# A change to a kernel

A Trainium2 kernel in Tile. Each change is traced through the code before it is run; then its result is given, and at the end why.

## The inputs

From the reference program:

~~~python
D_MODEL = 1024
BATCH = 1
SEQ = 256
DEPTH = 2
N_A = DEPTH // 2
N_B = DEPTH - N_A
N_DENSE = (DEPTH + 1) // 2
N_MOE = DEPTH // 2
GLA_HEADS = 4
GLA_DK = D_MODEL // 2 // GLA_HEADS
GLA_DV = D_MODEL // GLA_HEADS
GLA_QK = GLA_HEADS * GLA_DK
GLA_V = GLA_HEADS * GLA_DV
GLA_GATE_RANK = 16
GLA_GATE_NORM = 16.0
GLA_CHUNK = 64
GLA_IN = 2 * GLA_QK + GLA_V + GLA_GATE_RANK + GLA_V
SB_HEADS = 8
SB_HEAD_DIM = D_MODEL // SB_HEADS
SB_BLOCK = 128
FFN_DIM = 2816
N_EXPERTS = 8
TOP_K = 2
EXPERT_DIM = 3584
RMS_EPS = 1e-6
HEAD_DIM = 64
A_HEADS = 16
A_WIDTH = A_HEADS * HEAD_DIM
DILATED_PAIRS = ((128, 1), (512, 4), (2048, 16))
B_HEADS = D_MODEL // (2 * HEAD_DIM)
B_QK_WIDTH = 2 * B_HEADS * HEAD_DIM
B_V_DIM = 2 * HEAD_DIM
B_WIDTH = B_HEADS * B_V_DIM
IN_WIDTHS = (A_WIDTH, A_WIDTH, A_WIDTH, A_WIDTH,
             B_QK_WIDTH, B_QK_WIDTH, B_WIDTH, B_WIDTH,
             D_MODEL, D_MODEL)
IN_TOTAL = sum(IN_WIDTHS)
ROPE_THETA = 500000.0
ROPE_DIM = HEAD_DIM // 4
def setup_inputs(seed=0):
    out = dict(first_inputs(seed))
    for name, value in second_inputs(seed + 1).items():
        if name != "x":
            out[name + "_2"] = value
    return out
def setup_inputs(seed=0):
    import zlib
    import numpy as np
    out = dict(_drawn_inputs(seed))
    spreads = {}
    factors = {'norm_w_2': 3.996, 'lambda_k1_2': 3.127, 'subln_w_2': 8.0}
    for name, (base, spread) in spreads.items():
        noise = np.random.default_rng([zlib.crc32(name.encode()), seed]).standard_normal(out[name].shape)
        drawn = base * np.exp(spread * noise) if base else spread * noise
        out[name] = jnp.asarray(drawn.astype(out[name].dtype))
    for name, factor in factors.items():
        out[name] = (out[name] * factor).astype(out[name].dtype)
    return out
~~~

## The kernel

This version passes the check below. Parts that the changes do not touch are left out, as marked.

~~~python
import math
from contextlib import ExitStack
import numpy as np
import concourse.bass as bass
import concourse.tile as tile
from concourse import mybir
F32 = mybir.dt.float32
F32R = mybir.dt.float32r
I32 = mybir.dt.int32
AF = mybir.ActivationFunctionType
ALU = mybir.AluOpType
AX = mybir.AxisListType
P = 128
D = 1024
KT = D // P
S = 256
# ... lines 17 to 23 stand in the diff
NEG = -1e30
LOWEST = -3.0e38
def shape_constants():
    r = np.arange(P)
    a, b = r[:, None], r[None, :]
    same = (a // 64) == (b // 64)
    cols = {}
    cols["ident"] = np.eye(P)
    cols["pos_tri"] = np.where(a < b, 1.0, 0.0)
    cols["iota"] = np.broadcast_to(b, (P, P))
    e = np.arange(NE)
    cols["low"] = np.broadcast_to((e[None, :] < e[:, None]).astype(float).reshape(1, 64), (P, 64))
    cols["gla_tri"] = np.where(same & (a <= b), 1.0 / 16.0, 0.0)
    cols["gla_mask"] = np.where(a <= b, 1.0, 0.0)
    cols["sb_tri"] = np.where(a > b, -1.0, 0.0)
    cols["sb_mask"] = np.where(a < b, 1.0, 0.0)
    def rows(fn):
        out = np.zeros((P, 384))
# ... lines 42 to 44 left out
    def dil(d):
# ... lines 46 to 50 left out
    cols["causal"] = rows(lambda d: np.where(d >= 0, 0.0, NEG))
    inv = (1.0 / (np.float32(500000.0) ** (np.arange(0, 16, 2, dtype=np.float32) / np.float32(16)))).astype(np.float32)
    ang = np.arange(S, dtype=np.float32)[:, None] * inv[None, :]
    cos, sin = np.cos(ang), np.sin(ang)
# ... lines 55 to 60 stand in the diff
        x += v.shape[1]
# ... lines 62 to 68 stand in the diff
LA = 3
RAW = 4
MORE = 6
NFIRST = 3
DELAYS = {"gla": ((1, 3), (1, 3)), "ffn": ((1, 3), (1, 3)), "sb": ((3, 3), (1, 3)), "moe": ((1, 3), (2, 3)),
# ... lines 74 to 79 left out
def whole(ctx, tc, T, out, tap):
    nc = tc.nc
    mm = nc.tensor.matmul
    V, A = nc.vector, nc.scalar
    act = A.activation
    cpool = ctx.enter_context(tc.tile_pool(name="consts", bufs=1))
    ring = ctx.enter_context(tc.tile_pool(name="ring", bufs=1))
    psum = ctx.enter_context(tc.tile_pool(name="psum", bufs=1, space=bass.MemoryType.PSUM))
    ctx.enter_context(tc.manual_schedule())
    ALL = slice(None)
    counter = [0]
    def nm(s):
        counter[0] += 1
        return f"{s}_{counter[0]}"
    def flat(t):
        return t.rearrange("p a b -> p (a b)")
    rings, ring_at, held = {}, {}, {}
    def deal(**kw):
        rings.clear()
        ring_at.clear()
        for k, v in kw.items():
            rings[k] = v
            ring_at[k] = 0
    def bank(which):
        r = rings[which]
        until(lambda: any(b not in held for b in r))
        return take_bank(which)
    def grab(which):
        while all(b in held for b in rings[which]):
            yield
        return take_bank(which)
    def take_bank(which):
        r = rings[which]
        while r[ring_at[which] % len(r)] in held:
            ring_at[which] += 1
        b = r[ring_at[which] % len(r)]
        ring_at[which] += 1
        held[b] = psum.tile([P, 512], F32, tag=f"b{b}", name=nm(f"ps{which}"), bufs=1)
        return held[b]
    def drop(*pss):
        for ps in pss:
            b = [b for b in held if held[b] is ps]
            assert len(b) == 1
            del held[b[0]]
    now = [0]
    procs = []
    def spawn(gen, delay=1):
        procs.append([now[0] + delay, gen])
# ... lines 128 to 133 left out
    def tick():
        now[0] += 1
        for p in list(procs):
            if p[0] <= now[0]:
                try:
                    p[0] = now[0] + (next(p[1]) or 1)
                except StopIteration:
                    procs.remove(p)
    def until(cond):
        for _ in range(10000):
            if cond():
                return
            tick()
        raise RuntimeError("never ready")
# ... lines 148 to 150 left out
    X = cpool.tile([P, 2, D], F32, name="X")
    gains = cpool.tile([P, len(GAINS), KT], F32, name="gains_sb")
    consts = {}
    def load_consts(pool, i, parts=None):
        names = CONST_GROUPS[i]
        c0, c1 = CONST_AT[names[0]][0], CONST_AT[names[-1]][1]
        t = pool.tile([P, c1 - c0], F32, name=f"consts{i}")
        for n in names:
            a, b = CONST_AT[n]
            consts[n] = t[:, a - c0:b - c0]
        cuts = [c0] + (parts or []) + [c1]
        return [(t[:, a - c0:b - c0], T["consts"][:, a:b]) for a, b in zip(cuts, cuts[1:])]
# ... lines 163 to 165 left out
    for half in range(2):
        for tt in range(2):
            hs = slice(half * 512, (half + 1) * 512)
            nc.sync.dma_start(X[:, tt, hs], T["x"][0, tt * P:(tt + 1) * P, hs])
    def C(n):
        return consts[n]
    ident = C("ident")
    ones = cpool.tile([P, P], F32, name="ones")
    nc.gpsimd.memset(ones, 1.0)
    def bc_rows(ap2d, n):
# ... lines 176 to 184 stand in the diff
        add(f"gla_k{j}", w, 0, 8, 512 + j * 256, 256)
        add(f"gla_q{j}", w, 0, 8, j * 256, 256)
    for n, c0 in (("v", 1024), ("r", 2064)):
        for j in range(2):
            for c in range(2):
# ... lines 190 to 198 left out
    add("ffn_d10", T["ffn_w_down"][0], 2560, 2, 0, D)
    for j in range(4):
        for n in "kqv" if j else "kvq":
            add(f"sb_{n}{j}", T["sb_w_q"][0] if n == "q" else T["sb_w_kv"], 0, 8, j * 256 + (D if n == "v" else 0), 256, n != "v")
# ... lines 203 to 219 stand in the diff
    for l in range(2):
        for ns in [SEGS[:NFIRST]] + [[n] for n in SEGS[NFIRST:]]:
            for c in range(2):
                for n in ns:
                    add(f"h{l}_{n}_{c}", T["w_in_2"][l], c * 512, 4, SEG_AT[n[:2]] * D + int(n[2]) * 512, 512)
        for n, ww in (("pa", "w_proj_a_2"), ("pb", "w_proj_b_2")):
            for j in range(2):
                for c in range(2):
                    add(f"h{l}_{n}{j}_{c}", T[ww][l], c * 512, 4, j * 512, 512)
        for c in range(2):
            for j in range(2):
                add(f"h{l}_o{j}_{c}", T["w_out_2"][l], c * 512, 4, j * 512, 512)
# ... lines 232 to 239 stand in the diff
            i = st["dma"]
            src, a, b, _ = plan[order[i]]
            pool_, tag, until_i = slot = free.pop(0)
            if i >= until_i:
# ... lines 244 to 266 stand in the diff
        i = st["hi"]
        his[i] = part_tile("whi", i, LA + 2)
        A.copy(his[i], part_of(i))
        st["hi"] += 1
    def lo_next():
        i = st["lo"]
        los[i] = part_tile("wlo", i, LA + 1)
# ... lines 274 to 292 stand in the diff
        st["pos"] += 1
        return his.pop(i), los.pop(i)
    def mm3(o, a, b, start, stop):
        mm(o, a[0], b[0], start=start, stop=False)
        mm(o, a[0], b[1], start=False, stop=False)
        mm(o, a[1], b[0], start=False, stop=stop)
    def sl(pair, *idx):
        return (pair[0][idx], pair[1][idx])
    def toks(tt):
        return slice(tt * P, (tt + 1) * P)
    def cols(j):
        return slice(j * 512, (j + 1) * 512)
# ... lines 305 to 311 left out
        V.tensor_scalar(t.bitcast(I32), v.bitcast(I32), 1, None, op0=ALU.logical_shift_right)
# ... lines 313 to 323 left out
    def pair_tile(pool, tag, bufs=1):
        return (pool.tile([P, KT, S], F32R, tag=tag + "h", name=nm(tag + "h"), bufs=bufs),
                pool.tile([P, KT, S], F32R, tag=tag + "l", name=nm(tag + "l"), bufs=bufs))
    def turn_half(j, src, dsts, which, gcols, dones, gap=1):
        while sum(b not in held for b in rings[which]) < 2:
            yield
        kps = (2 * j, 2 * j + 1)
        pss = [take_bank(which) for _ in kps]
        for kp, ps in zip(kps, pss):
# ... lines 333 to 337 left out
        for i, ((hi, lo), g) in enumerate(zip(dsts, gcols)):
            while i and len(dones[0]) < 2:
                yield
            for kp, ps in zip(kps, pss):
                ks = (kp * 2, kp * 2 + 1)
# ... lines 343 to 353 left out
    class Norm:
        def __init__(self, pool, dsts, which, gcols, delays, R=False):
# ... lines 356 to 360 left out
            self.rstd = pool.tile([P, 2], F32, tag="rs_y", name=nm("ry"))
            self.ready = False
            self.R = pool.tile([P, S], F32, tag="rfree", name=nm("rfree")) if R else None
        def start(self, j):
            turn, squares = self.delays[j]
# ... lines 366 to 393 left out
    def gain(i):
        return gains[:, i, :]
    def proj_T(name, xT, which):
        pb = bank(which)
        ps = pb.rearrange("p (c t) -> p c t", c=2)
        for c in range(2):
            wt = part(name, c)
# ... lines 401 to 405 left out
    def proj_T_first(names, xTs, which, norm):
        until(lambda: 0 in norm.done)
        pump(st["pos"])
        ws = [part(n, c, ahead=False) for n in names for c in range(2)]
        pss = [bank(which) for _ in ws]
# ... lines 411 to 417 left out
    def proj(segs, xT, which, norm=None, wait=False):
# ... lines 419 to 422 left out
        pss = {}
# ... lines 424 to 441 left out
    def out_proj(prefix, xT, done, which, nxt, rows=None):
        pss = {}
# ... lines 444 to 469 left out
    t_at = [0]
    def T_pair():
        t_at[0] += 1
        return pair_tile(cpool, f"T{t_at[0] % 2}")
    deal(w=[0, 1, 2, 3], m=[4, 5], a=[6, 7], t=[6, 7], n=[4, 5, 6, 7])
    load_more()
    with tc.tile_pool(name="gla", bufs=1) as pool:
# ... lines 477 to 483 left out
        at = pool.tile([P, 4, 2, P], F32, name="at")
# ... lines 485 to 487 left out
        xT = T_pair()
        norm = Norm(cpool, [xT], "n", [gain(G_ATT0)], DELAYS["gla"], R=True)
# ... lines 490 to 499 left out
        for io in [base_consts[1]] + load_consts(pool, 1):
# ... lines 501 to 514 left out
        had = set()
# ... lines 516 to 609 left out
            state = pool.tile([P, 2, 256], F32, tag="st", name=nm("st"), bufs=2)
# ... lines 611 to 655 left out
        rstd = norm.rstd
        for j in range(2):
            def gated(j, tt, ps):
                sg = pool.tile([P, 512], F32, tag="sg", name=nm("sg"), bufs=4)
# ... lines 660 to 670 left out
        xT = T_pair()
        norm = Norm(cpool, [xT], "n", [gain(G_FFN0)], DELAYS["ffn"], R=True)
# ... lines 673 to 678 left out
    more = ctx.enter_context(ExitStack())
    more_pool = more.enter_context(tc.tile_pool(name="more", bufs=1))
    free.extend((more_pool, f"more{i}", past_moe) for i in range(MORE))
    load_more()
    deal(f=[0, 1, 2, 3], d=[0, 1, 2, 3], w=[4, 5, 6, 7], t=[6, 7], n=[4, 5, 6, 7])
    with tc.tile_pool(name="ffn", bufs=1) as pool:
# ... lines 685 to 703 left out
                 pool.tile([P, 2, S], F32R, tag="hl", name=nm("hl"), bufs=2))
# ... lines 705 to 714 left out
        def down(j):
            until(lambda: j in hs_)
            h = hs_.pop(j)
            ws = {}
            steps = [(kk, half) for kk in range(2) for half in range(2)]
            if j == 10:
                ws = {kk: part(f"ffn_d{j}", kk) for kk in range(2)}
                steps = [(kk, half) for half in range(2) for kk in range(2)]
            for kk, half in steps:
                if kk not in ws:
                    ws[kk] = part(f"ffn_d{j}", kk)
                for tt in range(2):
                    if (tt, half) not in acc:
                        acc[tt, half] = bank("d")
                    mm3(acc[tt, half], sl(h, ALL, kk, toks(tt)), sl(ws[kk], ALL, 0, cols(half)), j == 0 and kk == 0, j == 10 and kk == 1)
                if j == 10 and kk == 1:
                    def add_in(half=half):
                        for tt in range(2):
                            V.scalar_tensor_tensor(X[:, tt, cols(half)], acc[tt, half], norm.rstd[:, tt:tt + 1], X[:, tt, cols(half)], ALU.mult, ALU.add)
                            drop(acc[tt, half])
                        nxt.start(half)
                    after(1, add_in)
                tick()
        first = proj_T_first(["ffn_g0", "ffn_u0"], [xT, xT], "f", norm)
# ... lines 739 to 746 left out
        nxt = Norm(cpool, [kvT, aT], "n", [gain(G_KV), gain(G_ATT1)], DELAYS["sb"], R=True)
        down(10)
        norm = nxt
    if tap("ffn", X):
        return
    deal(f=[0, 1, 2, 3], w=[0, 1, 2, 3], z=[4, 5], s=[6], o=[7], t=[6, 7], n=[4, 5, 6, 7])
    with tc.tile_pool(name="sb", bufs=1) as pool:
        for io in load_consts(pool, 2):
# ... lines 755 to 759 left out
        rstd = norm.rstd
# ... lines 761 to 764 left out
            V.tensor_mul(diag(t), diag(t), C("sb_mask").unsqueeze(1).to_broadcast([P, 2, P]))
        def stick(h, q, k, v):
# ... lines 767 to 790 left out
            wt = pool.tile([P, 384], F32, tag="wt", name=nm("wt"), bufs=3)
# ... lines 792 to 856 left out
                valued.add(j)
            after(1, ev)
        xT = T_pair()
        norm = Norm(cpool, [xT], "n", [gain(G_FFN1)], DELAYS["moe"])
# ... lines 861 to 867 stand in the diff
        sel = pool.tile([P, 2, NE], F32, name="sel")
        pos = pool.tile([P, 2, NE], F32, name="pos")
# ... lines 870 to 877 stand in the diff
                for i in range(2):
                    e = 2 * pr + i
                    V.tensor_scalar(pick[:, tt, i, :], C("iota"), pos[:, tt, e:e + 1], sel[:, tt, e:e + 1], op0=ALU.is_equal, op1=ALU.mult)
        def route():
            lp = yield from grab("y")
            for k in range(KT):
                while k // 4 not in norm.done:
                    yield
# ... lines 886 to 892 stand in the diff
            yield
# ... lines 894 to 900 stand in the diff
                V.tensor_tensor(eq[:, tt], other[tt], mine[tt], ALU.is_equal)
            for tt in range(2):
                V.tensor_tensor(gt[:, tt], other[tt], mine[tt], ALU.is_gt)
            V.tensor_mul(eq, eq, C("low").rearrange("p (a b) -> p a b", a=NE).unsqueeze(1).to_broadcast([P, 2, NE, NE]))
# ... lines 905 to 916 left out
            for tt in range(2):
                V.tensor_scalar(lg[:, tt, :], lg[:, tt, :], rstd[:, tt:tt + 1], None, op0=ALU.mult)
            for j in range(2):
                for tt in range(2):
                    act(xs[0][:, tt, cols(j)], X[:, tt, cols(j)], AF.Copy, scale=rstd[:, tt:tt + 1])
# ... lines 922 to 928 stand in the diff
                    V.scalar_tensor_tensor(xs[1][:, tt, cols(j)], X[:, tt, cols(j)], rstd[:, tt:tt + 1], xs[0][:, tt, cols(j)], ALU.mult, ALU.subtract)
                if j == 0:
                    top = pool.tile([P, 2], F32, name="top")
                    V.tensor_reduce(top, lg, AX.X, ALU.max)
# ... lines 933 to 939 left out
            yield 2
            V.tensor_mul(gates_, gates_, sel)
            gsum = pool.tile([P, 2], F32, name="gsum")
            V.tensor_reduce(gsum, gates_, AX.X, ALU.add)
# ... lines 944 to 966 stand in the diff
                if last:
                    evac(*last)
# ... lines 969 to 1112 stand in the diff
                return ps
            def raw_weights(shape):
# ... lines 1115 to 1121 stand in the diff
            x2, y = xy[:, 0, :].rearrange("p (k t) -> p k t", k=KT), xy[:, 1, :]
            for k in range(KT):
                ps = bank("t")
                for i in range(4):
# ... lines 1126 to 1132 stand in the diff
                    for c in range(2):
                        wf = raw_weights([P, 4, 512])
                        nc.sync.dma_start(wf, chunk(T[ww][0, e], c * 512, 4, g * 512, 512))
# ... lines 1136 to 1148 stand in the diff
                    nc.sync.dma_start(wf, chunk(T["moe_w_down"][0, e], g * 512 + c * 256, 2, 0, D))
# ... lines 1150 to 1162 stand in the diff
                    ps = bank("t")
                    mm(ps, p2T[:, toks(tt)], y[:, cols(half)], start=True, stop=True)
                    V.scalar_tensor_tensor(X[:, tt, cols(half)], ps, gates_[:, tt, e:e + 1], X[:, tt, cols(half)], ALU.mult, ALU.add)
        fgains = []
        def spread_gain():
            fgain = pool.tile([P, D], F32, tag="xs_hi", name="fgain")
            fgains.append(fgain)
            row = pool.tile([1, D], F32, tag="xs_lo", name="fgain_row")
# ... lines 1171 to 1208 stand in the diff
        V.tensor_mul(fg, gain(G_FIN), gain(G_N20))
        class TwoNorms(Norm):
            def squares(self, j):
                if j == 0:
# ... lines 1213 to 1236 left out
                self.ready = True
                while len(self.done) < 2:
                    yield
                for tt in range(2):
# ... lines 1241 to 1249 stand in the diff
    deal(n=[6, 7, 4, 5, 3], w=[0, 1, 2], w0=[0, 1, 2, 3, 4, 5], w4=[0, 1, 2, 3], c=[3, 4], o=[5], t=[6, 7])
    with tc.tile_pool(name="hyb", bufs=1) as pool:
        lvec = pool.tile([P, 4, 2, 64], F32, name="lvec")
        subln = pool.tile([P, 2, P], F32, name="subln")
# ... lines 1254 to 1277 left out
        def rope_T(src, dst, key, ready):
            x = src.rearrange("p t (h d) -> p t h d", h=8)
            cs = C("cos").rearrange("p (t d) -> p t d", t=2).unsqueeze(2).to_broadcast([P, 2, 8, 16])
# ... lines 1281 to 1336 left out
        for l in range(2):
            hT = norm.dsts[0]
            rq = pool.tile([P, 2], F32, tag="rq", name=nm("rq"))
            ya = pool.tile([P, 2, D], F32, tag="ya", name=nm("ya"))
            yb = pool.tile([P, 2, D], F32, tag="yb", name=nm("yb"))
# ... lines 1342 to 1344 left out
            ready, fin = set(), set()
            obank = {}
            def dilated_pair(q, k, v, den, j, i):
# ... lines 1348 to 1359 left out
                if i % 2:
# ... lines 1361 to 1363 left out
                    for tt in range(2):
                        c0 = j * 512 + (i - 1) * P
# ... lines 1366 to 1415 left out
            for n in SEGS:
# ... lines 1417 to 1420 left out
                    dst = pool.tile([P, 4, S], F32, tag=kind[0] + "T", name=nm(kind + "T"), bufs=2)
# ... lines 1422 to 1459 left out
                if len(SEGS) - SEGS.index(n) > len(SEGS) - NFIRST:
                    if SEGS.index(n) == NFIRST - 1:
                        proj(segs, hT, "w0", norm, wait=True)
# ... lines 1463 to 1498 left out
                xg = pool.tile([P, 2, D], F32, tag="yb", name="xg")
# ... lines 1500 to 1549 left out
def kernel(**inputs):
# ... lines 1551 to 1553 left out
    arrays, T = {}, {}
    for name, a in lay_out(inputs).items():
        arrays[f"in_{name}_dram"] = a
        T[name] = nc.dram_tensor(f"in_{name}_dram", a.shape, mybir.dt.from_np(a.dtype), kind="ExternalInput").ap()
# ... lines 1558 to 1562 left out
~~~

## The check

Each version is built for the chip and then run in the instruction-level simulator with its race detector on. The run must end, and the outputs must be finite and agree with the reference within bounds. A version can fail by a data race, a semaphore race, a deadlock, NaN or inf, wrong values, a read of memory that it has not written, or a refusal by the build. The simulator fills memory that was never written with NaN and refuses most reads of bytes that still belong to an earlier tile. Tile gives a tile its slot at its first write; tiles of one tag take their slots in the order in which the code first writes them, while other ready work may be reordered; a deadlock over slots is found when the kernel is built. The race detector takes semaphore waits and drains, with what follows from them, as order. Queue order serves between TensorE's matmuls and transposes, except in the row-tile case below; on another engine it does not order a compute instruction's write after an earlier compute instruction's read, whatever the distance. It also counts as data races, when nothing orders them, two engines on one PSUM bank and 32-partition quadrant, reads included; two matmuls from different row tiles of one tiling mode into one bank and quadrant; and two Pool instructions in which different Q7 cores both read or both write the same 16 partitions, the cores being counted from each operand's start partition. A wait on an engine's compute instruction covers its earlier compute instructions. Most reads of SBUF or PSUM bytes last written under another tensor's name are refused, padding included.

## Change 1, to the kernel above

~~~diff
--- before.py
+++ after.py
@@ -17,7 +17,11 @@
 F = 2816
 NE = 8
 ED = 3584
-NGRP = ED // 512
+HALF = ED // 2
+QUART = ED // 4
+NB = QUART // P
+SLOTS, BEYOND = 64, 32
+QCOL = (0, QUART - 512, QUART, HALF - 512)
 IN2 = 10 * D
 EPS = 1e-6
 SUBLN_EPS = 1e-5
@@ -55,6 +59,9 @@
     cc = np.concatenate([cos, cos], 1).reshape(2, P, 16).transpose(1, 0, 2).reshape(P, 32)
     ss = np.concatenate([-sin, sin], 1).reshape(2, P, 16).transpose(1, 0, 2).reshape(P, 32)
     cols["cos"], cols["sin"] = cc, ss
+    cols["iota2"] = np.broadcast_to(b % SLOTS, (P, P))
+    for i in range(2):
+        cols[f"iota4{i}"] = np.broadcast_to(np.where(b // BEYOND % 2 == i, SLOTS + b % BEYOND, -1), (P, P))
     at, parts, x = {}, [], 0
     for n, v in cols.items():
         at[n] = (x, x + v.shape[1])
@@ -62,7 +69,7 @@
         parts.append(np.asarray(v, np.float32))
     return np.ascontiguousarray(np.concatenate(parts, 1)), at
 CONSTS, CONST_AT = shape_constants()
-CONST_GROUPS = [("ident", "pos_tri", "iota", "low"), ("gla_tri", "gla_mask"), ("sb_tri", "sb_mask"), ("dil", "causal", "cos", "sin")]
+CONST_GROUPS = [("ident", "pos_tri", "iota", "low"), ("gla_tri", "gla_mask"), ("sb_tri", "sb_mask"), ("dil", "causal", "cos", "sin"), ("iota2", "iota40", "iota41")]
 GAINS = [("attn_norm", 0), ("ffn_norm", 0), ("kv_norm", None), ("attn_norm", 1), ("ffn_norm", 1),
          ("norm_w_2", 0), ("norm_w_2", 1), ("final_norm", None)]
 G_ATT0, G_FFN0, G_KV, G_ATT1, G_FFN1, G_N20, G_N21, G_FIN = range(8)
@@ -176,9 +183,11 @@
         return bass.AP(tensor=ap2d.tensor, offset=ap2d.offset, ap=[[0, P], [1, n]])
     def chunk(w, r0, a, c0, b):
         return w[r0:r0 + a * P, c0:c0 + b].rearrange("(a p) c -> p a c", p=P)
-    plan, order = {}, []
-    def add(name, w, r0, a, c0, b, by_cols=None):
+    plan, order, split = {}, [], []
+    def add(name, w, r0, a, c0, b, by_cols=None, whole=False):
         plan[name] = (chunk(w, r0, a, c0, b), a, b, b == 256 if by_cols is None else by_cols)
+        if not whole:
+            split.append(len(order))
         order.append(name)
     w = T["gla_w_in"][0]
     for j in range(2):
@@ -203,17 +212,17 @@
     for c in range(2):
         for j in range(2):
             add(f"sb_o{j}_{c}", T["sb_w_out"][0], c * 512, 4, j * 512, 512)
-    moe_steps = [(e, g) for e in range(NE) for g in range(NGRP)]
+    moe_steps = [(e, g) for e in range(NE) for g in range(2)]
+    def add_downs(e, g):
+        for c in range(NB):
+            add(f"moe_d{e}_{g}_{c}", T["moe_w_down"][0, e], g * HALF + c * 256, 2, 0, D, whole=True)
     for i, (e, g) in enumerate(moe_steps):
         for n, ww in (("g", T["moe_w_gate"]), ("u", T["moe_w_up"])):
-            for c in range(2):
-                add(f"moe_{n}{e}_{g}_{c}", ww[0, e], c * 512, 4, g * 512, 512)
-        for (e1, g1) in ([moe_steps[i - 1]] if i else []) + ([(e, g)] if i == len(moe_steps) - 1 else []):
-            for c in range(2):
-                if (e1, g1) == moe_steps[-1]:
-                    add(f"moe_d{e1}_{g1}_{c}", T["moe_w_down"][0, e1], g1 * 512, 4, c * 512, 512)
-                else:
-                    add(f"moe_d{e1}_{g1}_{c}", T["moe_w_down"][0, e1], g1 * 512 + c * 256, 2, 0, D)
+            for k in range(KT):
+                add(f"moe_{n}{e}_{g}_{k}", ww[0, e], k * P, 1, g * HALF, HALF, whole=True)
+        if i:
+            add_downs(*moe_steps[i - 1])
+    add_downs(*moe_steps[-1])
     SEGS = ["qa0", "ka0", "va0", "qa1", "ka1", "va1", "qb0", "kb0", "vb0", "qb1", "kb1", "vb1",
             "ga0", "ga1", "gb0", "gb1", "za0", "za1", "zb0", "zb1"]
     SEG_AT = {n: i for i, n in enumerate(["qa", "ka", "va", "za", "qb", "kb", "vb", "zb", "ga", "gb"])}
@@ -232,8 +241,8 @@
     raws, his, los = {}, {}, {}
     free = [(ring, f"raw{i}", len(order)) for i in range(RAW)]
     slot_of = {}
-    st = {"dma": 0, "hi": 0, "lo": 0, "pos": 0}
-    NPART = 2 * len(order)
+    st = {"dma": 0, "hi": 0, "lo": 0, "pos": 0, "whole": next(i for i, n in enumerate(order) if n.startswith("moe"))}
+    NPART = 2 * len(split)
     past_moe = 1 + max(i for i, n in enumerate(order) if n.startswith("moe"))
     def load_more():
         while free and st["dma"] < len(order):
@@ -244,23 +253,31 @@
                 continue
             slot_of[i] = slot
             t = pool_.tile([P, 2048], F32, tag=tag, name=nm("raw"), bufs=1)
+            to = t[:, 0:a * b].rearrange("p (a b) -> p a b", a=a)
             if i == 0:
                 for h in range(2):
-                    nc.sync.dma_start(t.rearrange("p (a b) -> p a b", a=a)[:, :, h * P:(h + 1) * P], src[:, :, h * P:(h + 1) * P])
-            elif i == past_moe - 1:
-                for h in range(2):
-                    nc.sync.dma_start(t.rearrange("p (a b) -> p a b", a=a)[:, h * 2:h * 2 + 2], src[:, h * 2:h * 2 + 2])
+                    nc.sync.dma_start(to[:, :, h * P:(h + 1) * P], src[:, :, h * P:(h + 1) * P])
             else:
-                nc.sync.dma_start(t.rearrange("p (a b) -> p a b", a=a), src)
-            raws[i] = t.rearrange("p (a b) -> p a b", a=a)
+                nc.sync.dma_start(to, src)
+            raws[i] = to
             st["dma"] += 1
+    def chunk_at(name):
+        i = order.index(name)
+        assert i == st["whole"], (name, order[st["whole"]])
+        st["whole"] += 1
+        return i, raws[i]
+    def let_go(chunks):
+        for i in chunks:
+            raws.pop(i)
+            free.append(slot_of.pop(i))
+        load_more()
     def part_of(i):
-        src, a, b, by_cols = plan[order[i // 2]]
+        src, a, b, by_cols = plan[order[split[i // 2]]]
         h = i % 2
-        t = raws[i // 2]
+        t = raws[split[i // 2]]
         return t[:, :, h * P:(h + 1) * P] if by_cols else t[:, h * a // 2:(h + 1) * a // 2, :]
     def part_tile(tag, i, bufs):
-        src, a, b, by_cols = plan[order[i // 2]]
+        src, a, b, by_cols = plan[order[split[i // 2]]]
         t = ring.tile([P, 1024], F32R, tag=tag, name=nm(tag), bufs=bufs)
         return t.rearrange("p (a b) -> p a b", a=a if by_cols else a // 2)
     def hi_next():
@@ -274,19 +291,19 @@
         V.tensor_sub(los[i], part_of(i), his[i])
         st["lo"] += 1
         if i % 2 == 1:
-            raws.pop(i // 2)
-            free.append(slot_of.pop(i // 2))
-            load_more()
+            let_go([split[i // 2]])
     def pump(pos):
-        while st["lo"] < min(pos + LA + 1, NPART):
+        def ready(n, ahead):
+            return st[n] < min(pos + ahead, NPART) and split[st[n] // 2] in raws
+        while ready("lo", LA + 1):
             if st["hi"] <= st["lo"]:
                 hi_next()
             lo_next()
-        while st["hi"] < min(pos + LA + 2, NPART):
+        while ready("hi", LA + 2):
             hi_next()
     def part(name, half, ahead=True, lag=0):
         i = st["pos"]
-        assert (order[i // 2], i % 2) == (name, half), (order[i // 2], name, half)
+        assert (order[split[i // 2]], i % 2) == (name, half), (order[split[i // 2]], name, half)
         if ahead:
             pump(i - lag)
         assert i in los
@@ -861,7 +878,7 @@
         out_proj("sb_o", oT, odone, "w", norm.start)
     if tap("sb", X):
         return
-    deal(w=[0, 1, 2, 3], y=[4, 5], t=[6, 7], n=[4, 5, 6, 7, 0, 1, 2, 3], fg=[0, 1], fy=[2, 3])
+    deal(w=[0, 1, 2, 3], o=[4], y=[5], z=[6], s=[7, 2, 3], t=[4, 7], n=[4, 5, 6, 7, 0, 1, 2, 3], fg=[0, 1], fy=[2, 3])
     with tc.tile_pool(name="moe", bufs=1) as pool:
         rstd = norm.rstd
         lg = pool.tile([P, 2, NE], F32, name="lg")
@@ -870,8 +887,11 @@
         xs = (pool.tile([P, 2, D], F32R, name="xs_hi"), pool.tile([P, 2, D], F32R, name="xs_lo"))
         gates_ = pool.tile([P, 2, NE], F32, name="gates_")
         most_i = pool.tile([P, 1], I32, name="most_i")
-        picks, picksT = {}, {}
-        had = set()
+        for io in load_consts(pool, 4):
+            A.dma_start(*io)
+        picks = {}
+        zeros = pool.tile([P, BEYOND], F32, name="zeros")
+        nc.gpsimd.memset(zeros, 0.0)
         def pick_pair(pr):
             pick = picks[pr] = pool.tile([P, 2, 2, P], F32R, tag="pick", name=nm("pick"))
             for tt in range(2):
@@ -886,7 +906,7 @@
                 mm3(lp[0:NE, 0:S], sl(wr, ALL, k), sl(xT, ALL, k), k == 0, k == KT - 1)
                 if k % 4 == 3:
                     yield
-            lT = pool.tile([NE, S], F32, tag="s", name="lT", bufs=2)
+            lT = ring.tile([NE, S], F32, tag="wlo", name="lT", bufs=LA + 1)
             V.tensor_copy(lT, lp[0:NE, 0:S])
             for tt in range(2):
                 nc.tensor.transpose(lp[:, S + tt * NE:S + (tt + 1) * NE], lT[:, toks(tt)], ident[0:NE, 0:NE])
@@ -894,7 +914,7 @@
             V.tensor_copy(flat(lg), lp[:, S:S + 2 * NE])
             drop(lp)
             rank = pool.tile([P, 2, NE], F32, name="rank")
-            gt, eq = (pool.tile([P, 2, NE, NE], F32, tag="s", name=n, bufs=2) for n in ("gt", "eq"))
+            gt, eq = (ring.tile([P, 2, NE, NE], F32, tag="wlo", name=n, bufs=LA + 1) for n in ("gt", "eq"))
             other = [lg[:, tt, :].unsqueeze(1).to_broadcast([P, NE, NE]) for tt in range(2)]
             mine = [lg[:, tt, :].unsqueeze(2).to_broadcast([P, NE, NE]) for tt in range(2)]
             for tt in range(2):
@@ -922,7 +942,6 @@
                 if j == 0:
                     V.tensor_copy(flat(pos), ps[:, 0:2 * NE])
                     pick_pair(0)
-                    had.add("pick")
                 else:
                     act(gates_, gates_, AF.Exp)
                 for tt in range(2):
@@ -944,23 +963,23 @@
             V.reciprocal(gsum, gsum)
             V.tensor_mul(gates_, gates_, gsum.unsqueeze(2).to_broadcast([P, 2, NE]))
         xes, done_k = {}, {}
-        free.append((pool, "extra", past_moe))
+        free.extend((pool, f"extra{i}", past_moe) for i in range(2))
         load_more()
         def gather(pr, gap):
             pick = picks[pr]
-            xe = xes[pr] = T_pair() if pr == 0 else pair_tile(cpool, f"T{t_at[0] % 2}")
+            if pr == 0:
+                t_at[0] += 1
+            xe = xes[pr] = cpool.tile([P, KT, S], F32, tag=f"T{t_at[0] % 2}{'hl'[pr % 2]}", name=nm("xe"))
             done_k[pr] = 0
             def evac(kp, pb):
                 ks = (2 * kp, 2 * kp + 1)
                 for kk in ks:
-                    act(xe[0][:, kk, :], pb[:, (kk % 2) * S:(kk % 2 + 1) * S], AF.Copy, scale=gain(G_FFN1)[:, kk:kk + 1])
-                for kk in ks:
-                    V.scalar_tensor_tensor(xe[1][:, kk, :], pb[:, (kk % 2) * S:(kk % 2 + 1) * S], gain(G_FFN1)[:, kk:kk + 1], xe[0][:, kk, :], ALU.mult, ALU.subtract)
+                    act(xe[:, kk, :], pb[:, (kk % 2) * S:(kk % 2 + 1) * S], AF.Copy, scale=gain(G_FFN1)[:, kk:kk + 1])
                 drop(pb)
                 done_k[pr] = 2 * kp + 2
             last = None
             for kp in range(KT // 2):
-                pb = yield from grab("t")
+                pb = yield from grab("s")
                 for k in (2 * kp, 2 * kp + 1):
                     for i in range(4):
                         mm(pb[:, (k % 2) * S:(k % 2 + 1) * S], xs[i % 2][:, i // 2, k * P:(k + 1) * P], flat(pick[:, i // 2]), start=i == 0, stop=i == 3)
@@ -969,144 +988,149 @@
                 last = kp, pb
                 yield gap
             evac(*last)
-            if pr == 0:
-                yield from turn_picks(pr)
-        def turn_picks(pr):
-            pb = yield from grab("t")
-            for e in range(2):
-                for tt in range(2):
-                    nc.tensor.transpose(pb[:, e * S + tt * P:e * S + (tt + 1) * P], picks[pr][:, tt, e, :].bitcast(F32), ident)
-            yield
-            picksT[pr] = pool.tile([P, 2, S], F32R, tag="pickT", name=nm("pickT"))
-            V.tensor_copy(flat(picksT[pr]), pb)
-            drop(pb)
-        def scatter(e, ys, nxt, halves=(0, 1)):
+        picksT = {}
+        def turn_picks(e):
+            pd = pool.tile([P, 3, 2, P], F32, tag="pd", name=nm("pd"))
+            for i, n in enumerate(("iota2", "iota40", "iota41")):
+                for tt in range(2):
+                    V.tensor_scalar(pd[:, i, tt, :], C(n), pos[:, tt, e:e + 1], sel[:, tt, e:e + 1], op0=ALU.is_equal, op1=ALU.mult)
+            yield
+            picksT[e] = pool.tile([P, 3, S], F32, tag="pickT", name=nm("pickT"))
+            for i0, n in ((0, 2), (2, 1)):
+                pb = yield from grab("s")
+                for i in range(n):
+                    for tt in range(2):
+                        nc.tensor.transpose(pb[:, i * S + tt * P:i * S + (tt + 1) * P], pd[:, i0 + i, tt, :], ident)
+                yield
+                V.tensor_copy(flat(picksT[e][:, i0:i0 + n, :]), pb[:, 0:n * S])
+                drop(pb)
+        def scatter(e, y, z, nxt, ring_):
+            ys = pool.tile([P, 512], F32, tag="ys", name=nm("ys"))
+            zs = pool.tile([P, 256], F32, tag="zs", name=nm("zs"))
+            V.tensor_copy(ys, y)
+            A.copy(zs, z[:, 0:256])
+            drop(y, z)
+            yield
+            pT = picksT.pop(e)
+            pbs = {}
+            for tt in range(2):
+                while sum(b not in held for b in rings[ring_]) < 2:
+                    yield
+                for half in range(2):
+                    pbs[tt, half] = take_bank(ring_)
+                for half in range(2):
+                    r = slice(half * 64, half * 64 + 64)
+                    mm(pbs[tt, half], pT[r, 0, toks(tt)], ys[r, :], start=True, stop=False)
+                for i in range(2):
+                    for half in range(2):
+                        r = slice(half * 64, half * 64 + 64)
+                        mm(pbs[tt, half][:, i * 256:i * 256 + 256], pT[r, 1 + i, toks(tt)], zs[r, :], start=False, stop=i == 1)
+                yield
+                if not nxt:
+                    for half in range(2):
+                        V.scalar_tensor_tensor(X[:, tt, cols(half)], pbs[tt, half], gates_[:, tt, e:e + 1], X[:, tt, cols(half)], ALU.mult, ALU.add)
+                        drop(pbs[tt, half])
             if nxt:
-                last = pool.tile([P, 2, D], F32R, tag="xs_lo", name="last")
-            for half in range(2):
-                while half not in halves:
-                    yield
-                if nxt:
-                    yh = [last[:, i, cols(half)] for i in range(2)]
-                else:
-                    yh = [pool.tile([P, 512], F32R, tag=n, name=nm(n)) for n in ("yh", "yl")]
-                A.copy(yh[0], ys[half])
-                V.tensor_sub(yh[1], ys[half], yh[0])
-                drop(ys[half])
-                yield 2
-                pbs = []
-                for tt in range(2):
-                    pb = yield from grab("t")
-                    pbs.append(pb)
-                    for i in range(2):
-                        mm(pb, picksT[e // 2][:, e % 2, toks(tt)], yh[i], start=i == 0, stop=i == 1)
-                yield
-                for tt in range(2):
-                    V.scalar_tensor_tensor(X[:, tt, cols(half)], pbs[tt], gates_[:, tt, e:e + 1], X[:, tt, cols(half)], ALU.mult, ALU.add)
-                drop(*pbs)
-                if nxt:
+                for half in range(2):
+                    for tt in range(2):
+                        V.scalar_tensor_tensor(X[:, tt, cols(half)], pbs[tt, half], gates_[:, tt, e:e + 1], X[:, tt, cols(half)], ALU.mult, ALU.add)
+                        drop(pbs[tt, half])
                     nxt(half)
             scattered.add(e)
+        def beyond(e, work, otherwise=None):
+            work()
         def up(e, g, n):
-            ps = bank("w")
-            for c in range(2):
-                for half in range(2):
-                    wt = part(f"moe_{n}{e}_{g}_{c}", half)
-                    for kk in range(2):
-                        k = c * 4 + half * 2 + kk
-                        until(lambda: done_k.get(e // 2, 0) > k)
-                        mm3(ps, sl(xes[e // 2], ALL, k, toks(e % 2)), sl(wt, ALL, kk), k == 0, k == KT - 1)
+            xe = xes[e // 2]
+            c0 = e % 2 * P
+            mine, more_ = slice(c0, c0 + SLOTS), slice(c0 + SLOTS, c0 + SLOTS + BEYOND)
+            pss = [bank("w"), bank("w")]
+            po = None
+            for kb in range(2):
+                ws = []
+                for k in range(4 * kb, 4 * kb + 4):
+                    until(lambda: done_k.get(e // 2, 0) > k)
+                    ws.append(chunk_at(f"moe_{n}{e}_{g}_{k}"))
+                    w_ = ws[-1][1][:, 0, :]
+                    for ps, a, b in ((pss[0], 0, 512), (pss[1], 512, QUART)):
+                        for half in range(2):
+                            mm(ps[half * 64:half * 64 + 64, 0:b - a], xe[:, k, mine], w_[:, half * QUART + a:half * QUART + b],
+                               start=k == 0, stop=k == KT - 1)
                     tick()
-            return ps
-        hTs, ys, scattered, halves_done = {}, {}, set(), set()
-        def gate_and_turn(e, g, gps, ups):
-            s = pool.tile([P, 512], F32, tag="s", name=nm("s"), bufs=2)
-            act(s, gps, AF.Silu)
-            drop(gps)
-            yield from times_and_turn(e, g, s, ups)
-        def times_and_turn(e, g, s, ups):
+                if po is None:
+                    po = bank("o")
+                def work():
+                    for j, (_, w_) in enumerate(ws):
+                        k = 4 * kb + j
+                        for q in range(4):
+                            mm(po[q * 32:q * 32 + 32, :], xe[:, k, more_], w_[:, 0, QCOL[q]:QCOL[q] + 512], start=k == 0, stop=k == KT - 1)
+                beyond(e, work)
+                let_go(i for i, _ in ws)
+                tick()
+            return pss, po
+        hTs, ys, scattered = {}, {}, set()
+        def gate_and_turn(e, g, gates, ups):
+            pss, po = gates
+            s = ring.tile([P, QUART], F32, tag="wlo", name=nm("s"), bufs=LA + 1)
+            so = ring.tile([P, 512], F32, tag="wlo", name=nm("so"), bufs=LA + 1)
+            act(s[:, 0:512], pss[0], AF.Silu)
+            act(s[:, 512:QUART], pss[1][:, 0:QUART - 512], AF.Silu)
+            drop(*pss)
+            act(so, po, AF.Silu)
+            drop(po)
             while not ups:
                 yield
-            yield
-            V.tensor_mul(s, s, ups[0])
-            drop(ups[0])
-            yield 3
-            yield from turn(e, g, s)
-        def turn(e, g, s):
-            hT = (pool.tile([P, 4, P], F32R, tag="hTh", name=nm("hTh"), bufs=2), pool.tile([P, 4, P], F32R, tag="hTl", name=nm("hTl"), bufs=2))
-            pb = yield from grab("t")
-            for i in range(4):
-                nc.tensor.transpose(pb[:, i * P:(i + 1) * P], s[:, i * P:(i + 1) * P], ident)
-            yield
-            A.copy(flat(hT[0]), pb)
-            yield
-            V.tensor_sub(flat(hT[1]), pb, flat(hT[0]))
-            drop(pb)
-            hTs[e, g] = hT
-        def all_rows(g, ups):
-            pg = proj_rows(f"moe_g0_{g}")
-            def gates():
-                sg = [pool.tile([P, 512], F32, tag="s", name=nm("s"), bufs=2) for _ in range(2)]
-                while done_k.get(0, 0) < 8:
-                    yield
-                for tt in range(2):
-                    act(sg[tt], pg[tt], AF.Silu, scale=rstd[:, tt:tt + 1])
-                drop(*pg)
-                h = [[pool.tile([P, 512], F32R, tag=n, name=nm("hd"), bufs=2) for _ in range(2)] for n in ("hTh", "hTl")]
-                for tt in range(2):
-                    A.copy(h[0][tt], sg[tt])
-                yield
-                for tt in range(2):
-                    V.tensor_sub(h[1][tt], sg[tt], h[0][tt])
-                while "pick" not in had:
-                    yield
-                yield 2
-                pb = yield from grab("t")
-                for i in range(4):
-                    mm(pb, picks[0][:, i // 2, 0, :], h[i % 2][i // 2], start=i == 0, stop=i == 3)
-                yield
-                s = pool.tile([P, 512], F32, tag="s", name=nm("s"), bufs=2)
-                V.tensor_copy(s, pb)
+            pss, po = ups
+            V.tensor_mul(s[:, 0:512], s[:, 0:512], pss[0])
+            V.tensor_mul(s[:, 512:QUART], s[:, 512:QUART], pss[1][:, 0:QUART - 512])
+            drop(*pss)
+            V.tensor_mul(so, so, po)
+            drop(po)
+            yield 2
+            hT = ring.tile([P, NB, P], F32, tag="whi", name=nm("hT"), bufs=LA + 2)
+            hTo = ring.tile([P, 4, P], F32, tag="whi", name=nm("hTo"), bufs=LA + 2)
+            for i, (src, dst) in enumerate(((s[:, 0:512], hT[:, 0:4, :]), (s[:, 512:QUART], hT[:, 4:NB, :]), (so, hTo))):
+                n = dst.shape[1]
+                pb = yield from grab("s")
+                for b in range(n):
+                    nc.tensor.transpose(pb[:, b * P:(b + 1) * P], src[:, b * P:(b + 1) * P], ident)
+                yield
+                (A.copy if i % 2 else V.tensor_copy)(flat(dst), pb[:, 0:n * P])
                 drop(pb)
-                yield from times_and_turn(0, g, s, ups)
-            spawn(gates())
-        def proj_rows(name):
-            pss = [bank("w"), bank("w")]
-            for c in range(2):
-                until(lambda: c in norm.done)
-                for half in range(2):
-                    wt = part(f"{name}_{c}", half)
-                    for tt in range(2):
-                        for kk in range(2):
-                            k = c * 4 + half * 2 + kk
-                            mm3(pss[tt], sl(xT, ALL, k, toks(tt)), sl(wt, ALL, kk), k == 0, k == KT - 1)
-                        tick()
-            return pss
+            hTs[e, g] = hT, hTo
         def down(e, g, nxt=None):
             until(lambda: (e, g) in hTs)
-            hT = hTs.pop((e, g))
+            hT, hTo = hTs.pop((e, g))
             if g == 0:
-                ys[e] = [bank("y"), bank("y")]
-            if nxt:
-                spawn(scatter(e, ys[e], nxt, halves_done))
-                for half in range(2):
-                    for c in range(2):
-                        wt = part(f"moe_d{e}_{g}_{half}", c, lag=2)
-                        for kk in range(2):
-                            mm3(ys[e][half], sl(hT, ALL, c * 2 + kk), sl(wt, ALL, kk), False, c + kk == 2)
-                        tick()
-                    halves_done.add(half)
-                return
-            for c in range(2):
-                for kk in range(2):
-                    wt = part(f"moe_d{e}_{g}_{c}", kk, lag=1 if e == NE - 1 and g == NGRP - 2 else 0)
-                    i = c * 2 + kk
-                    for half in range(2):
-                        mm3(ys[e][half], sl(hT, ALL, i), sl(wt, ALL, 0, cols(half)), g == 0 and i == 0, g == NGRP - 1 and i == 3)
+                ys[e] = [bank("y"), bank("z")]
+            y, z = ys[e]
+            for cs in ((0, 1, 2, 3), (4, 5, 6)):
+                ws = []
+                for c in cs:
+                    ws.append(chunk_at(f"moe_d{e}_{g}_{c}"))
+                    for a in range(2):
+                        h, i = divmod(2 * c + a, NB)
+                        for half in range(2):
+                            mm(y[half * 64:half * 64 + 64, :], hT[:, i, h * 64:h * 64 + 64], ws[-1][1][:, a, cols(half)],
+                               start=(g, c, a) == (0, 0, 0), stop=(g, c, a) == (1, NB - 1, 1))
                     tick()
-            if g == NGRP - 1:
-                spawn(scatter(e, ys.pop(e), nxt))
-        def second(e):
+                def work():
+                    for c, (_, w_) in zip(cs, ws):
+                        for a in range(2):
+                            h, i = divmod(2 * c + a, NB)
+                            o = 2 * h + (i >= 4)
+                            b = i - (3 if i >= 4 else 0)
+                            for q in range(4):
+                                mm(z[q * 32:q * 32 + 32, 0:256], hTo[:, b, o * 32:o * 32 + 32], w_[:, a, q * 256:(q + 1) * 256],
+                                   start=(g, c, a) == (0, 0, 0), stop=(g, c, a) == (1, NB - 1, 1))
+                def nothing():
+                    for q in range(4):
+                        mm(z[q * 32:q * 32 + 32, 0:256], zeros, xes[e // 2][:, 0, :], start=True, stop=True)
+                beyond(e, work, nothing if (g, cs[0]) == (0, 0) else None)
+                let_go(i for i, _ in ws)
+                tick()
+            if g == 1:
+                spawn(scatter(e, *ys.pop(e), nxt, "l" if nxt else "s"))
+        def second(e, first):
             def bank(which):
                 ps = take_bank(which)
                 drop(ps)
@@ -1115,7 +1139,7 @@
                 return cpool.tile(shape, F32, tag=f"T{(t_at[0] + 1) % 2}h", name=nm("wf"))
             p2 = pool.tile([P, 2, P], F32R, tag="pick", name=nm("p2"))
             sh = pool.tile([P, 2], F32, tag="sh", name=nm("sh"))
-            V.tensor_scalar(sh, pos[:, :, e], -float(P), None, op0=ALU.add)
+            V.tensor_scalar(sh, pos[:, :, e], -float(first), None, op0=ALU.add)
             for tt in range(2):
                 V.tensor_scalar(p2[:, tt, :], C("iota"), sh[:, tt:tt + 1], sel[:, tt, e:e + 1], op0=ALU.is_equal, op1=ALU.mult)
             xy = cpool.tile([P, 2, D], F32, tag=f"T{(t_at[0] + 1) % 2}l", name=nm("xy"))
@@ -1126,7 +1150,7 @@
                     mm(ps[:, 0:P], xs[i % 2][:, i // 2, k * P:(k + 1) * P], p2[:, i // 2, :], start=i == 0, stop=i == 3)
                 act(x2[:, k, :], ps[:, 0:P], AF.Copy, scale=gain(G_FFN1)[:, k:k + 1])
             yb = [bank("fy"), bank("fy")]
-            for g in range(NGRP):
+            for g in range(ED // 512):
                 gu = []
                 for ww in ("moe_w_gate", "moe_w_up"):
                     o = bank("fg")
@@ -1136,13 +1160,13 @@
                         for kk in range(4):
                             mm(o, x2[:, c * 4 + kk, :], wf[:, kk, :], start=c + kk == 0, stop=c * 4 + kk == KT - 1)
                     gu.append(o)
-                h = pool.tile([P, 512], F32, tag="s", name=nm("s"), bufs=2)
+                h = ring.tile([P, 512], F32, tag="wlo", name=nm("s"), bufs=LA + 1)
                 act(h, gu[0], AF.Silu)
                 V.tensor_mul(h, h, gu[1])
                 ps = bank("t")
                 for i in range(4):
                     nc.tensor.transpose(ps[:, i * P:(i + 1) * P], h[:, i * P:(i + 1) * P], ident)
-                hT = pool.tile([P, 4, P], F32, tag="s", name=nm("hTf"), bufs=2)
+                hT = ring.tile([P, 4, P], F32, tag="wlo", name=nm("hTf"), bufs=LA + 1)
                 V.tensor_copy(flat(hT), ps)
                 for c in range(2):
                     wf = raw_weights([P, 2, D])
@@ -1150,13 +1174,13 @@
                     for kk in range(2):
                         for half in range(2):
                             i = c * 2 + kk
-                            mm(yb[half], hT[:, i, :], wf[:, kk, cols(half)], start=g == 0 and i == 0, stop=g == NGRP - 1 and i == 3)
+                            mm(yb[half], hT[:, i, :], wf[:, kk, cols(half)], start=g == 0 and i == 0, stop=g == ED // 512 - 1 and i == 3)
             for half in range(2):
                 V.tensor_copy(y[:, cols(half)], yb[half])
             ps = bank("t")
             for tt in range(2):
                 nc.tensor.transpose(ps[:, toks(tt)], p2[:, tt, :].bitcast(F32), ident)
-            p2T = pool.tile([P, S], F32, tag="s", name=nm("p2T"), bufs=2)
+            p2T = ring.tile([P, S], F32, tag="wlo", name=nm("p2T"), bufs=LA + 1)
             V.tensor_copy(p2T, ps[:, 0:S])
             for tt in range(2):
                 for half in range(2):
@@ -1171,38 +1195,38 @@
             A.dma_start(row, T["final_norm"].unsqueeze(0))
             yield 8
             for j in range(2):
-                ps = yield from grab("t")
+                ps = yield from grab("s")
                 mm(ps, ones[0:1, :], row[:, cols(j)], start=True, stop=True)
                 yield
                 V.tensor_copy(fgain[:, cols(j)], ps)
                 drop(ps)
         spawn(route(), 0)
         tick()
-        ups = []
-        all_rows(0, ups)
         until(lambda: 0 in xes)
-        free.extend((cpool, f"T{(t_at[0] + 1) % 2}{x}", order.index(f"moe_g{NE - 1}_2_0")) for x in "hl")
+        free.extend((cpool, f"T{(t_at[0] + 1) % 2}{x}", order.index("moe_g6_0_0")) for x in "hl")
         load_more()
-        ups.append(up(0, 0, "u"))
-        prev = (0, 0)
-        for e, g in moe_steps[1:]:
-            if g == 3 and e == NE - 1:
+        prev = None
+        for e, g in moe_steps:
+            if (e, g) == (NE - 2, 1):
                 drain()
-                with tc.If(nc.values_load(most_i[0:1, 0:1], min_val=0, max_val=S) > P):
-                    for e2 in range(NE):
-                        second(e2)
-            if (e, g) == (NE - 1, 4):
+                most_v = nc.values_load(most_i[0:1, 0:1], min_val=0, max_val=S)
+                for first in (SLOTS + BEYOND, SLOTS + BEYOND + P):
+                    with tc.If(most_v > first):
+                        for e2 in range(NE):
+                            second(e2, first)
+            if (e, g) == (NE - 1, 0):
                 spawn(spread_gain())
-            if g == 5 and e % 2 == 1 and e < NE - 1:
+            if g == 0 and e % 2 and e < NE - 1:
                 pick_pair(e // 2 + 1)
-            if g == 2 and e % 2 == 0 and e:
-                spawn(turn_picks(e // 2))
-            gps, ups = up(e, g, "g"), []
-            spawn(gate_and_turn(e, g, gps, ups))
-            ups.append(up(e, g, "u"))
-            if g == NGRP - 1 and e % 2 == 1 and e < NE - 1:
+            if g == 1:
+                spawn(turn_picks(e))
+            gates, ups = up(e, g, "g"), []
+            spawn(gate_and_turn(e, g, gates, ups))
+            ups.extend(up(e, g, "u"))
+            if g == 1 and e % 2 == 1 and e < NE - 1:
                 spawn(gather(e // 2 + 1, 1), 0)
-            down(*prev)
+            if prev:
+                down(*prev)
             prev = (e, g)
         hT0 = T_pair()
         fg = cpool.tile([P, KT], F32, name="fg")
@@ -1241,9 +1265,11 @@
                     yield 3
                     V.tensor_scalar(X[:, tt, :], self.xf[:, tt, :], res[:, tt:tt + 1], None, op0=ALU.mult)
         rings["n"] = [0, 1, 2, 3]
+        rings["l"], ring_at["l"] = [7, 4, 5, 6], 0
         norm = TwoNorms(cpool, [hT0], "n", [fg], DELAYS["hyb0"])
         down(*prev, norm.start)
         until(lambda: NE - 1 in scattered)
+        pump(st["pos"])
     more.close()
     if tap("moe", X):
         return
~~~

### Trace

1. Hunks in order.
- Constants: `HALF`=1792, `QUART`=896, `NB`=7, `SLOTS`=64, `BEYOND`=32, `QCOL`=(0, 384, 896, 1280); new `iota2`, `iota40`, `iota41` as const group 4.
- `add(..., whole)`, `split`, `chunk_at`, `let_go`: MoE weights are used raw in F32, as chunks [128,1,1792] (gate, up) and [128,2,1024] (down).
- `pump` gains a test `in raws`.
- PSUM deal: w=0–3, o=4, y=5, z=6, s=7,2,3, t=4,7; last scatter ring l=7,4,5,6.
- `zeros` memset; `lT`, `gt`, `eq`, `s`, `so` move to tag `wlo` (4 slots), `hT`, `hTo` to `whi` (5 slots).
- `gather` writes one F32 tile, tag `T?h`/`T?l`; a second `extra` raw slot.
- `turn_picks`, `scatter`, `up`, `gate_and_turn`, `down` are rewritten; `second(e, first)` runs for first = 96 and 224.

2. Raw slots. 4 + 6 + 2 slots, plus 2 lent T tags. `up` holds 4 chunks before `let_go`, `down` 4 or 3. The plan order is g(0..7), u(0..7), previous downs, and the main loop consumes in that order, so the `chunk_at` assert holds. `to = t[:, 0:a * b]` covers 1792 of 2048 columns and only `raws[i] = to` is read. The lent T slots end at `moe_g6_0_0`; those chunks are released by `down(5,0)`, before `second` at (6,1) reuses the tags.

3. `up`. For k=0 four matmuls into the `pss` banks carry `start`: bank `pss[0]` partitions 0–63 and 64–127, 512 wide, then `pss[1]` 384 wide. The Trainium skill, "PSUM — Partial Sum Buffer", states that a first matmul clears the written-bits of the bank only on the quadrants it writes. The halves use quadrants 0–1 and 2–3, so neither wipes the other. `po` uses one quadrant per q, and `QCOL[3]`+512 = 1792 stays in bounds. All operands start at partition 0 with K=128: one row tile, column tiles on disjoint partitions. The silu reads `pss[1][:, 0:QUART - 512]`, exactly the written 384 columns.

4. `down` indices. Rows of chunk c, a are block 2c+a; `divmod(2 * c + a, NB)` gives (0,0) for 0, (1,0) for 7, (1,6) for 13. `hT[:, i, h*64:...]` holds slot columns of half h, block i: matches. For `hTo`: h=0, i=3 gives o=0, b=3, ED block 3; i=4 gives o=1, b=1, offset 384+128=512, block 4; h=1, i=6 gives o=3, b=3, offset 1280+384=1664, block 13. The duplicated b=0 of o=1,3 is never used. `beyond` always calls `work()`, so `nothing` and `zeros` have no reader.

5. `turn_picks` and `scatter` values. `iota2` puts slot p at columns p and 64+p, matching `ys` rows half*64+p. `iota40` marks columns 0–31 and 64–95, which are `zs` quadrants q=0 and q=2; for half=1, i=0 the output columns are 512–767, that is q=2. `iota41` gives q=1 and 3. Slots 0–95 are covered here; `second` covers 96–223 and 224 upward. After the `start=True` matmul over 512 columns the two z matmuls add onto set bits.

6. Row tiles in `scatter`. `pT[r, ...]` and `ys[r, :]` start at partition 0 or 64 with K=64: two row tiles. Within one tt they go to different banks, `pbs[tt, 0]` and `pbs[tt, 1]`. Does a bank cross row tiles between tt=0 and tt=1? In ring s a reused bank is first read by `V.scalar_tensor_tensor(X...)`, which waits for the row-tile matmul; the next writer waits for that read under the same tag `b{b}`. That chain is semaphore order. In ring l four distinct banks are taken; 5 and 6 come free by `drop(y, z)` after the copies. No conflict arises.

7. Banks 2, 3 shared by w and s. `held` is keyed by bank number across rings, and `bank`/`grab` skip held banks. `bank("w")` is called twice in sequence, each with its own `until`. Could both sides starve? `gate_and_turn` drops the gate banks in its first step, one tick after spawn. The up call needs bank 4 at kb=0 after four ticks; the gate's `po` is dropped by then. `scatter` needs two free of 7,2,3; the up banks are dropped when `ups` fills, and `down`'s `until` ticks. `bank("y")` for e waits on scatter(e−1), whose first step drops 5 and 6.

8. Two engines on one bank. `A.copy` and `V.tensor_copy` in `gate_and_turn` read separate `pb` tiles; `ys` comes from bank 5 on VectorE, `zs` from bank 6 on ScalarE. Each `V.tensor_mul` takes one PSUM input with both at partition 0.

9. Slots of `wlo` (4) and `whi` (5). With `LA`=3 the last `part` calls of `sb_o` are clipped by `split[...] in raws`: the next split chunk is `h0_qa0_0`, not loaded until late. So no parts are held early in the MoE. `route` takes three `wlo` tiles, each step two, freed after the transposes. `whi`: `hT(prev)` pair plus the current pair is four live at most. `part` is not called during the MoE, so `pump` runs again only at the final `pump(st["pos"])`. Are the hybrid chunks in `raws` then? After `past_moe` only the 4 ring slots accept; `let_go` in the last downs refills them, giving 4 chunks or up to that, and `pump` needs parts pos..pos+4, three chunks at most, stopping short without error. The hybrid `proj` lines are left out.

10. `xe` tags. pr=0 raises `t_at`, so `xe` alternates h and l of the tag other than `xT`. gather(1) writes l while h is still read by down-free `up(1,1,"u")`, already issued. gather(3) is spawned at (5,1) and drained before the `If`. `second` uses the other T tags, whose `xT` readers ended in `route`. After the loop `T_pair()` takes those other tags, not `xe(3)`'s.

11. Single-slot tags. `pick_pair(pr+1)` at (odd e, 0) follows gather(pr), finished since `up` waited on `done_k`. `pickT` has one slot: turn_picks(e) is spawned at (e,1); scatter(e−1) was spawned at the end of (e,0), needs about three ticks, and pops `picksT[e-1]`. The new tile's first write comes after spawn delay, a yield, a grab, and another yield. Order at risk: the `V.tensor_copy` into `picksT[e]` before the tt=1 matmuls of scatter(e−1). Counting ticks from T0: down's last tick T0+... scatter is spawned after it, runs copies at +1, tt=0 at +2, tt=1 at +3 (banks permitting; up holds two of w). turn_picks runs at +1, transposes at +2, copy at +3, after scatter in list order. If tt=1 is delayed, the copy waits on VectorE for tt=1 matmuls that need a bank freed by earlier VectorE work: the tt=0 adds are issued at +3 before the copy, and the copied bank is 's other member. With `up` holding 2 and 3 a delay is possible, but `bank("w")` at (e,1) start finds the ring pointer after 16 takes per two steps at 0,1 for gates and 2,3 for ups, so 7,2,3 are free of w: scatter takes two, turn_picks one; at +3 scatter drops two, retakes two, issues tt=1 before the copy.

12. `xs_lo` reuse: `fgain` and `row` take the `xs` tags at (7,0), after `second` at (6,1), the last reader. Space: new `pd` 3 KiB, `pickT` 3, `ys` 2, `zs` 1, consts 1.5, `extra1` 8; removed `s` 4, `hTh/hTl` 8, `yh/yl` 4, old `pickT` 2: growth near 0.6 KiB; the total cannot be formed.

13. Weighing. No fault was met. The riskiest new access is the row-tiled scatter into banks of ring s, closed by `pbs[tt, half] = take_bank(ring_)` with the VectorE read between reuses; next is the single `pickT` slot of step 11. The version is expected to pass.

Verdict before the run: it passes the check (chance of passing: 62 in 100).

### Result

The version passed the check.

## Why change 1 passed

A near version failed with a data race:

~~~text
PsumBankConflict: PSUM bank conflict (core 0): PE WRITE(pss_736_5158) and the earlier PE WRITE(pss_736_5158) both use PSUM bank 7, partitions 0-31, and nothing orders them: the earlier instruction is PE instruction #3344 and engine PE is only synchronized with PE instructions through #3333. PSUM collision: two Tensor Engine matmuls from different row tiles (stationary operands at SBUF partitions 0 and 32, tiling mode 32x128) write the same PSUM bank quadrant (partitions 0-127 and 0-127) without ordering. The PE array runs different row tiles of one tiling mode concurrently; on trn2 this is NRT error 1004 (PSUM_COLLISION) at 4 or more fp32 columns per matmul and silently wrong sums at 1-2 col [cut]
~~~

From that version to this one (the hunks that bear on the fault; 2 others are left out):

~~~diff
--- before.py
+++ after.py
@@ -36,6 +36,4 @@
     cols["pos_tri"] = np.where(a < b, 1.0, 0.0)
     cols["iota"] = np.broadcast_to(b, (P, P))
-    cols["iota2"] = np.broadcast_to(b % SLOTS, (P, P))
-    cols["iota4"] = np.broadcast_to(SLOTS + b % BEYOND, (P, P))
     e = np.arange(NE)
     cols["low"] = np.broadcast_to((e[None, :] < e[:, None]).astype(float).reshape(1, 64), (P, 64))
@@ -62,4 +60,7 @@
     ss = np.concatenate([-sin, sin], 1).reshape(2, P, 16).transpose(1, 0, 2).reshape(P, 32)
     cols["cos"], cols["sin"] = cc, ss
+    cols["iota2"] = np.broadcast_to(b % SLOTS, (P, P))
+    for i in range(2):
+        cols[f"iota4{i}"] = np.broadcast_to(np.where(b // BEYOND % 2 == i, SLOTS + b % BEYOND, -1), (P, P))
     at, parts, x = {}, [], 0
     for n, v in cols.items():
@@ -988,17 +991,18 @@
         picksT = {}
         def turn_picks(e):
-            pd = pool.tile([P, 2, 2, P], F32, tag="pd", name=nm("pd"))
-            for i, n in enumerate(("iota2", "iota4")):
+            pd = pool.tile([P, 3, 2, P], F32, tag="pd", name=nm("pd"))
+            for i, n in enumerate(("iota2", "iota40", "iota41")):
                 for tt in range(2):
                     V.tensor_scalar(pd[:, i, tt, :], C(n), pos[:, tt, e:e + 1], sel[:, tt, e:e + 1], op0=ALU.is_equal, op1=ALU.mult)
             yield
-            pb = yield from grab("s")
-            for i in range(2):
-                for tt in range(2):
-                    nc.tensor.transpose(pb[:, i * S + tt * P:i * S + (tt + 1) * P], pd[:, i, tt, :], ident)
-            yield
-            picksT[e] = pool.tile([P, 2, S], F32, tag="pickT", name=nm("pickT"), bufs=2)
-            V.tensor_copy(flat(picksT[e]), pb)
-            drop(pb)
+            picksT[e] = pool.tile([P, 3, S], F32, tag="pickT", name=nm("pickT"))
+            for i0, n in ((0, 2), (2, 1)):
+                pb = yield from grab("s")
+                for i in range(n):
+                    for tt in range(2):
+                        nc.tensor.transpose(pb[:, i * S + tt * P:i * S + (tt + 1) * P], pd[:, i0 + i, tt, :], ident)
+                yield
+                V.tensor_copy(flat(picksT[e][:, i0:i0 + n, :]), pb[:, 0:n * S])
+                drop(pb)
         def scatter(e, y, z, nxt, ring_):
             ys = pool.tile([P, 512], F32, tag="ys", name=nm("ys"))
@@ -1018,7 +1022,8 @@
                     r = slice(half * 64, half * 64 + 64)
                     mm(pbs[tt, half], pT[r, 0, toks(tt)], ys[r, :], start=True, stop=False)
-                for q in (0, 2, 1, 3):
-                    r = slice(q * 32, q * 32 + 32)
-                    mm(pbs[tt, q // 2][:, q % 2 * 256:q % 2 * 256 + 256], pT[r, 1, toks(tt)], zs[r, :], start=False, stop=q % 2 == 1)
+                for i in range(2):
+                    for half in range(2):
+                        r = slice(half * 64, half * 64 + 64)
+                        mm(pbs[tt, half][:, i * 256:i * 256 + 256], pT[r, 1 + i, toks(tt)], zs[r, :], start=False, stop=i == 1)
                 yield
                 if not nxt:
~~~

The easiest place to break is `scatter`, where the overflow rows `zs` are added into `pbs[tt, half]`. The rule comes from the check and from the Trainium skill, "PSUM — Partial Sum Buffer": matmuls from different row tiles of one tiling mode must not write one bank and quadrant at once, and TensorE queue order does not separate them.

In the near version, `for q in (0, 2, 1, 3)` sliced `pT[r, 1, toks(tt)]` at `q * 32` and wrote `pbs[tt, q // 2]`. So q=0 and q=1, with stationary operands at partitions 0 and 32, both wrote `pbs[tt, 0]`. These are the pair in the message: one tile `pss_736_5158` of ring s, bank 7, "partitions 0 and 32, tiling mode 32x128"; q=1 is the only slice in the printed lines that starts at partition 32 and writes a tile of that ring. Message and skill page agree.

Here `r = slice(half * 64, half * 64 + 64)` and the output `pbs[tt, half]` use the same `half`, so each PSUM tile is written by one row tile only. The choice of 32-row quarter moved into the data: `iota40` and `iota41` hold -1 in the other quarter's columns, `is_equal` gives zeros there, and a K=64 matmul picks only q = 2·half + i of `zs`. A run on the chip: not run.

The trace in hindsight. Step 6 decided it ("two row tiles ... go to different banks"); step 5 confirmed the masks.

Step 11's "0,1 for gates and 2,3 for ups, so 7,2,3 are free of w" holds during the `g` call, where `scatter` and `turn_picks` run, but not during the `u` call: banks 2 and 3 belong to both w and s and are held by w during the `u` call. False is "16 takes per two steps"; each step takes 2+2 banks, so 8.

The pass settles the `pickT` slot order, the `wlo`/`whi` slots and the space total that step 12 left unformed. Step 9 rested on the left-out hybrid `proj` lines, step 11 on tick counts made by hand.

To carry over. When a change slices matmul operands at partitions 0/32/64/96 with K below 128, list for each PSUM tile the start partitions of all matmuls that write it; two row tiles of one tiling mode into one bank and quadrant need separate banks, a semaphore wait or an explicit drain between them, or, as here, operands brought to one row tile.
